# A change to a kernel

A Trainium2 kernel in Tile. Each change is traced through the code before it is run; then its result is given, and at the end why.

## The inputs

From the reference program:

~~~python
D_MODEL = 1024
BATCH = 1
SEQ = 512
DEPTH = 2
N_MIXERS = 3
POOL_WINDOWS = (2, 4, 8, 16)
POOL_GROUPS = len(POOL_WINDOWS)
POOL_GROUP_DIM = D_MODEL // POOL_GROUPS
SGU_CHUNK = 128
SGU_WIDTH = D_MODEL
SGU_HEAD_DIM = 128
SGU_HEADS = SGU_WIDTH // SGU_HEAD_DIM
MLA_HEADS = 16
MLA_Q_LORA = 256
MLA_KV_LORA = 128
MLA_NOPE = 128
MLA_ROPE = 64
MLA_V = 128
ROPE_THETA = 10000.0
Q_BLOCK = 128
D_FF = 4 * D_MODEL
RMS_EPS = 1e-6
LN_EPS = 1e-5
MAX_POS_OFFSET = 4096
N_POOL_LAYERS = len(range(0, DEPTH, N_MIXERS))
N_SGU_LAYERS = len(range(1, DEPTH, N_MIXERS))
N_MLA_LAYERS = len(range(2, DEPTH, N_MIXERS))
kernel_name = 'hybrid_pool_sgu_mla_decoder'
~~~

The reference program's inputs, by name, type and shape:

~~~text
x: float32 [1, 512, 1024]
c: float32 [1, 1024]
positions: int32 [1, 512]
ada_w: float32 [2, 1024, 6144]
ada_b: float32 [2, 6144]
norm_mix_g: float32 [2, 1024]
norm_mlp_g: float32 [2, 1024]
pool_w: float32 [1, 4, 256, 256]
pool_scale: float32 [1, 1024]
sgu_w_in: float32 [1, 1024, 2048]
sgu_ln_g: float32 [1, 1024]
sgu_ln_b: float32 [1, 1024]
sgu_w_s: float32 [1, 8, 128, 128]
sgu_b_s: float32 [1, 8, 128]
sgu_w_out: float32 [1, 1024, 1024]
mla_w_dq_dkv: float32 [0, 1024, 448]
mla_q_norm_g: float32 [0, 256]
mla_kv_norm_g: float32 [0, 128]
mla_w_uq: float32 [0, 256, 3072]
mla_w_ukv: float32 [0, 128, 4096]
mla_w_o: float32 [0, 2048, 1024]
mlp_w1: float32 [2, 1024, 4096]
mlp_w2: float32 [2, 4096, 1024]
final_g: float32 [1024]
~~~

## The kernel

This version passes the check below. Parts that the changes do not touch are left out, as marked.

~~~python
from contextlib import ExitStack
import concourse.bass as bass
import concourse.tile as tile
from concourse import mybir
from concourse._compat import with_exitstack
F32 = mybir.dt.float32
F32R = mybir.dt.float32r
AF = mybir.ActivationFunctionType
ALU = mybir.AluOpType
PSUM = bass.MemoryType.PSUM
PE = mybir.EngineType.PE
P = 128
D = 1024
S = 512
KD = D // P
NT = S // P
HEADS = 8
RMS_EPS = 1e-6
LN_EPS = 1e-5
SWEEP = 7
LATE = 5
PAD = 8
UNDER = 16
RESET = 48
POPS = (3, 3, 3, 2, 2, 1, 1, 1)
PLAIN = [(0, 1, 0), (0, 1, 1), (1, 0, 0)]
LEAD = 4
EX = 12
EXW, EXE, EXP, LAG, AHEAD = 3, 1.75, 61, 3, 5
LINE = 128
V_C, V_ADAB, V_MIX, V_MLP, V_N = 0, 8, 104, 120, 136
def c_sc(n, k):
    return 24 * n + 2 * k
def c_sh(n, k):
    return 24 * n + 2 * k + 1
def c_g(n, k):
    return 24 * n + 16 + k
LOADS = """
    x m20 ag2 m22 m21 m23 gt11 pw2 gt10 m12 m10 m13 m11 m33 ag0 m01 pw1 m02 m00 m03 m32 m30 ag3 pw0 m31
    n11 pw3 raw0 n00 n21 n01 raw1
"""
WORK = """
    cab edge sq0 rowc sq2 sq3 sq1V rms m20 m22 rowp m21 m23 gt11 fin2 bandr gm2 win2 we2 gt10 pd2 win1 m12
    pr2 win3 m10 gc1 m11 bc1 ad21 m13 gm0 ad20 sm23 fin1 m33 we1 pd1 win0 m01 sm22 m02 m00 m03 pr1 ad10
    fin0 pd0 m32 gm3 m30 we0 pr0 m31 fin3 sm10 pd3 ad11 we3 sm21 sm11 hi0 pr3 sm20 ad00 sm13 sm12 sm01
    ad01 sm02 sm03 n00 tn2 sm00 tn0 ad30 s3 ad31 n01 sm30 sm31 sm33 sm32 td2 tot td0 tn3 nf0 n21 n11 tn1
    diag td3 td1 lo0
"""
GM = [0, 2, 3]
GT = [1]
BUSY = {"rowc": 10, "gm2": 7, "win2": 3, "gm3": 2, "rb": 2, "sweep": 4}
EARLY = 2
@with_exitstack
def decoder_kernel(ctx: ExitStack, tc: tile.TileContext, xtok, vecs, rows, fgrow, ada0, adag, ada1, pool_w, w1s, w1f, w1b, w2, w_v, w_u, w_o, wsT, lnp, bs, out):
    nc = tc.nc
    V, A, G, T = nc.vector, nc.scalar, nc.gpsimd, nc.tensor
    ctx.enter_context(tc.manual_schedule(engines={PE}))
    big = ctx.enter_context(tc.tile_pool(name="big", bufs=1))
    w4 = ctx.enter_context(tc.tile_pool(name="w4", bufs=3))
    wts = ctx.enter_context(tc.tile_pool(name="wts", bufs=5))
    cp = ctx.enter_context(tc.tile_pool(name="cp", bufs=1))
    sm = ctx.enter_context(tc.tile_pool(name="sm", bufs=3))
    ps = ctx.enter_context(tc.tile_pool(name="ps", bufs=4, space=PSUM))
    xz = ctx.enter_context(tc.tile_pool(name="xz", bufs=4, space=PSUM))
    ALL = slice(None)
    tok = [slice(P * t, P * t + P) for t in range(NT)]
    def shift(pool, words):
        if words % LINE:
            pool.tile([P, words % LINE], F32, name="shift", tag=f"shift{len(shifts)}", bufs=1)
            shifts.append(words)
    shifts = []
    def f32(t):
        return t.bitcast(F32)
    def bank(name, pool=None):
        pool = pool or ps
        t = pool.tile([P, S], F32, name=name, tag="mm" if pool is ps else "xz")
        if pool is ps:
            given.append(t)
        return t
    given = []
    def seeded(full, name, w):
        for t in reversed(given[-2:]):
            if any(t is u for u in full):
                full[:] = [u for u in full if u is not t]
                return t
        t = bank(name)
        T.matmul(t, w[:, 0:P], w[:, 0:S], start=True, stop=True, skip_group_check=True)
        return t
    vec = cp.tile([P, V_N], F32, name="vec")
    nc.sync.dma_start(vec, vecs)
    ones = cp.tile([P, P], F32, name="ones")
    V.memset(ones, 1.0)
    mhalf = cp.tile([P, 4], F32, name="mhalf")
    G.memset(mhalf, -0.5)
    ident = cp.tile([P, P], F32, name="ident")
    G.memset(ident, 0.0)
    G.affine_select(out=ident, in_=ident, compare_op=ALU.not_equal, fill=1.0, base=0, pattern=[[-1, P]], channel_multiplier=1)
    mods = [cp.tile([P, 48], F32, name=f"mods{i}") for i in range(2)]
    scl = [[cp.tile([P, KD], F32, name=f"scl{i}{n}") for n in range(2)] for i in range(2)]
    late = []
    def slot(tag, shape, name, dt=F32):
        pool = big if tag in ("P0", "P1", "P2", "P3", "R0", "R1", "R2", "S6", "S7") else late[0]
        return pool.tile(shape, dt, name=name, tag=tag)
    def hparts(tags):
        return [slot(t, [P, 2, 2, S], "hb", F32R) for t in tags]
# ... lines 106 to 109 left out
    cb = big.tile([P, D], F32, name="cb", tag="cb")
    gbs = [big.tile([P, D], F32, name="gb", tag="gb")]
    def X(t):
        return x_[t // 2][:, t % 2]
    def H(k, c):
        return h_[k // 2][:, 0, k % 2, c], h_[k // 2][:, 1, k % 2, c]
    def H2(k, c):
        return h_[k // 2][:, 0, :, c], h_[k // 2][:, 1, :, c]
    shift(sm, 64)
    def mod(i, c):
        return mods[i][:, c : c + 1]
    def raw4(src, name="raw"):
        r = w4.tile([P, D], F32, name=name, tag="w4")
        nc.sync.dma_start(r, src)
        return r
    def wtile(tag, dt=F32R):
        return wts.tile([P, D + 64], dt, name=tag, tag=tag)
    def wpair(at=0):
        return tuple(wtile(tag)[:, at : at + D] for tag in ("wh", "wl"))
    def split(r, n=1, at=0):
        h, l = wpair(at)
        for q in range(n):
            c = slice(D // n * q, D // n * (q + 1))
            A.activation(h[:, c], r[:, c], AF.Copy)
            V.tensor_tensor(l[:, c], r[:, c], f32(h[:, c]), ALU.subtract)
        return h, l
    def cut(hl_, *ix):
        return hl_[0][ix], hl_[1][ix]
    def mm3(o, w, m, first, last, two={}, **kw):
        (wh, wl), (mh, ml) = w, m
        for q, (a, b) in enumerate(((wl, mh), (wh, ml), (wh, mh))):
            at = two.get(q)
            for c in (slice(0, at), slice(at, None)) if at else (ALL,):
                T.matmul(o[:, c], a, b[:, c], start=first and q == 0 and not c.start, stop=last and q == 2 and c.stop is None, **kw)
    def finish_mods(i, b, pm):
        V.tensor_tensor(mods[i][:, 2 * b : 2 * b + 2], pm, vec[:, V_ADAB + 48 * i + 2 * b : V_ADAB + 48 * i + 2 * b + 2], ALU.add)
        n, q = divmod(b, 12)
        if q < 8:
            g0 = (V_MIX, V_MLP)[n] + 8 * i + q
            V.scalar_tensor_tensor(scl[i][n][:, q : q + 1], mod(i, 2 * b), 1.0, vec[:, g0 : g0 + 1], ALU.add, ALU.mult)
    pmv = {}
    def ada_tile(i, t, src, get):
        r = get()
        nc.sync.dma_start(r, src)
        ada_column(i, t, r)
    def ada_column(i, t, r, keep=lambda ins: ins):
        b, j = divmod(t, 2)
        if j == 0:
            pmv[i, b] = sm.tile([P, 2], F32, name="pmv", tag="pmv")
        keep(V.scalar_tensor_tensor(r, r, 1.0, cb, ALU.mult, ALU.mult, accum_out=pmv[i, b][:, j : j + 1]))
        if j == 1:
            finish_mods(i, b, pmv.pop((i, b)))
    def get4():
        return w4.tile([P, D], F32, name="ada", tag="w4")
    def ada_pair(i, b, src, tag):
        r = slot(tag, [P, 2, D], "ada")
        nc.sync.dma_start(r, src.rearrange("q p c -> p q c"))
        pm = sm.tile([P, 2], F32, name="pmv", tag="pmv")
        for j in range(2):
            V.scalar_tensor_tensor(r[:, j], r[:, j], 1.0, cb, ALU.mult, ALU.mult, accum_out=pm[:, j : j + 1])
        finish_mods(i, b, pm)
    dram = ctx.enter_context(tc.tile_pool(name="dram", bufs=1, space=bass.MemoryType.DRAM))
    def spread_cols(cols, name):
        po = bank("pb")[0:KD, 0:P]
        T.transpose(po, cols, ident)
        r = sm.tile([KD, P], F32, name="line", tag="line", bufs=1)
        A.activation(r, po, AF.Copy)
        line = dram.tile([KD, P], F32, name=name)
        G.dma_start(line, r)
        gbs[:] = [big.tile([P, D], F32, name="gb", tag="gb")]
        G.dma_start(gbs[0], line.rearrange("(o k) p -> o (k p)", o=1).to_broadcast([P, D]))
    xd = {}
    def spill(h):
        xd[h] = dram.tile([P, 2, D], F32, name=f"xd{h}")
        G.dma_start(xd[h], x_[h])
    def reload(h, tag):
        x_[h] = slot(tag, [P, 2, D], f"x{h}")
        nc.sync.dma_start(x_[h], xd[h])
    def power(v, n):
        r = sm.tile([P, n], F32, name="rr", tag=f"rr{n}")
        G.tensor_tensor(r, v, mhalf[:, 0:n], ALU.pow)
        return r
    def rsqrt(src, mul, eps, n):
        v = sm.tile([P, n], F32, name="rv", tag=f"rv{n}")
        V.tensor_scalar(v, src, mul, eps, ALU.mult, ALU.add)
        return power(v, n)
    with (
        tc.tile_pool(name="st", bufs=1) as st,
        tc.tile_pool(name="st2", bufs=2) as st2,
        tc.manual_schedule(engines={mybir.EngineType.DVE, mybir.EngineType.Activation, mybir.EngineType.SP}),
    ):
        row = st.tile([P, D], F32, name="row")
        for r in range(3):
            (nc.sync, nc.scalar)[r > 0].dma_start(row[32 * r : 32 * r + 1], rows[r : r + 1])
        W = P + 16
        band = st.tile([P, 2, 4, W], F32, name="band")
# ... lines 206 to 212 left out
        edge = st.tile([P, 16], F32, name="edge")
        for t in range(16):
            V.memset(edge[:, t : t + 1], 1.0 / (t + 1))
        def edges():
            for g in range(4):
                win = 2 << g
                m = band[:, 0, g, : win - 1]
                V.scalar_tensor_tensor(m, edge[:, : win - 1], float(win), m, ALU.mult, ALU.mult)
            m = band.rearrange("p n g w -> p (n g) w")[:, :, 0:P]
            V.tensor_tensor(m, m, ident.unsqueeze(1).to_broadcast([P, 8, P]), ALU.subtract)
        ss = cp.tile([P, NT], F32, name="ss")
        sqs = {e: st.tile([P, D], F32, name=f"sq{j}") for j, e in enumerate((V, A))}
        def squares(out, t, c, on):
            j = sqs[on][:, 0 : c.stop - c.start]
            if on is A:
                A.activation(j, X(t)[:, c], AF.Square, scale=D**-0.5, accum_out=out)
            else:
                V.scalar_tensor_tensor(j, X(t)[:, c], 1.0 / D, X(t)[:, c], ALU.mult, ALU.mult, accum_out=out)
        ca = st.tile([P, KD], F32, name="ca")
        A.activation(ca, vec[:, V_C : V_C + KD], AF.Silu)
        cab = st.tile([P, KD, P], F32, name="cab")
        psb = st.tile([P, D], F32, name="psb")
        def busy(name, o, what=None):
            what = cab.rearrange("p k c -> p (k c)") if what is None else what
            n = min(256, what.shape[-1])
            for _ in range(BUSY.get(name, 0)):
                T.matmul(o[:, 0:n], ones, what[:, 0:n], start=True, stop=True)
        def spread_row(o, r, f):
            for n in range(2):
                pc = bank("pc")
                if (r, n) == (0, 0):
                    busy("rowc", pc, ones)
                T.matmul(pc, ones[32 * r : 32 * r + 1, :], row[32 * r : 32 * r + 1, S * n : S * n + S], start=True, stop=True)
                A.activation(o[:, S * n : S * n + S], pc, f)
        bandr = st.tile([P, NT, 4, W], F32, name="bandr")
        rt = []
        def rms():
            v0 = sm.tile([P, NT], F32, name="rv4", tag="rv4")
            V.tensor_scalar(v0, ss, RMS_EPS, None, ALU.add)
            rt.append(power(v0, NT))
        def bands():
            for t in range(NT):
                A.activation(bandr[:, t], band[:, 1 if t else 0], AF.Copy, scale=rt[0][:, t : t + 1])
        slots = [(w4, "w4")] * 3 + [(wts, "wh"), (wts, "wl")] * 5
        tiles, taken, nslot = {}, {tag: [] for tag in ("w4", "wh", "wl")}, [0]
        queue = LOADS.split()
        pw = st.tile([P, KD, 256], F32, name="pw")
        def places(name):
            kind = name.rstrip("0123456789")
            if kind == "n" and int(name[1]) > 1:
                return slots[0:1]
            return [slots[(nslot[0] + j) % len(slots)] for j in range({"ag": 2, "m": 1, "gt": 1, "n": 1}.get(kind, 0))]
        def load(name):
            kind, d = name.rstrip("0123456789"), [int(c) for c in name if c.isdigit()]
            for j, (pool, tag) in enumerate(places(name)):
                r = pool.tile([P, D], F32, name="ada", tag=tag) if pool is w4 else wtile(tag, F32)[:, 0:D]
                src = {"ag": lambda g: adag[GM.index(g), j], "m": lambda g, q: ada0[4 * g + q], "gt": lambda g, q: ada0[32 + 2 * GT.index(g) + q], "n": lambda k, q: ada0[16 + 2 * k + q]}[kind]
                nc.sync.dma_start(r, src(*d))
                tiles[name, j] = r, tag, len(taken[tag])
                taken[tag].append(False)
                nslot[0] += kind != "n" or d[0] <= 1
            if kind == "x":
                for t in range(NT):
                    nc.sync.dma_start(X(t), xtok[t])
            elif kind == "pw":
                c = slice(2 * d[0], 2 * d[0] + 2)
                nc.sync.dma_start(pw[:, c], pool_w[:, c])
            elif kind == "raw":
                sweep_load(d[0])
        def loads():
            def free(pool, tag):
                bufs = 3 if pool is w4 else 5
                return len(taken[tag]) < bufs or taken[tag][-bufs]
            while queue and all(free(*at) for at in places(queue[0])):
                load(queue.pop(0))
        def take(name, j=0):
            r, tag, n = tiles.pop((name, j))
            taken[tag][n] = True
            return r
        def column(name, out):
            r = take(name)
            V.scalar_tensor_tensor(r, r, 1.0, cb, ALU.mult, ALU.mult, accum_out=out)
        b0 = st.tile([P, KD], F32, name="b0")
        pm4 = [sm.tile([P, 4], F32, name="pm4", tag=f"pm4{g}", bufs=1) for g in range(4)]
        pmg = [sm.tile([P, 2], F32, name="pmg", tag=f"pmg{g}", bufs=1) for g in range(4)]
        def m(g, j):
            column(f"m{g}{j}", pm4[g][:, j : j + 1])
        def fin(g):
            win = 2 << g
            c, k = slice(4 * g, 4 * g + 4), slice(2 * g, 2 * g + 2)
            V.tensor_tensor(mods[0][:, c], pm4[g], vec[:, V_ADAB + c.start : V_ADAB + c.stop], ALU.add)
            V.scalar_tensor_tensor(scl[0][0][:, k], mods[0][:, c.start : c.stop : 2], 1.0, vec[:, V_MIX + k.start : V_MIX + k.stop], ALU.add, ALU.mult)
            sh = mods[0][:, c.start + 1 : c.stop : 2]
            V.scalar_tensor_tensor(b0[:, k], sh, win * (1.0 / win), sh, ALU.mult, ALU.subtract)
        pgs, dgs = {}, {}
        def gm(g):
            po = pgs[g] = bank("pg", xz)[:, 0:256]
            busy(f"gm{g}", po)
            for j in range(2):
                r = take(f"ag{g}", j).rearrange("p (k c) -> p k c", k=4)
                for k in range(4):
                    T.matmul(po, cab[:, 4 * j + k], r[:, k], start=(j + k == 0), stop=False)
            T.matmul(po, ones[32:33, :], row[32:33, 256 * g : 256 * g + 256], start=False, stop=True)
        def gt(g, j):
            column(f"gt{g}{j}", pmg[g][:, j : j + 1])
        def gc(g):
            pm = pmg[g]
            dg = dgs[g] = st2.tile([P, 2, P], F32, name="dgg", tag="dgg")
            V.tensor_tensor(pm, pm, vec[:, V_ADAB + c_g(0, 2 * g) : V_ADAB + c_g(0, 2 * g) + 2], ALU.add)
            for j in range(2):
                A.activation(dg[:, j], ident, AF.Copy, scale=pm[:, j : j + 1])
        def bc(g):
            pgs[g] = bank("pg", xz)[:, 0:256]
            T.matmul(pgs[g], ones, dgs.pop(g), start=True, stop=True)
        def we(g):
            gp = st2.tile([P, 256], F32, name="gp", tag="gp")
            V.tensor_tensor(gp, pgs.pop(g), psb[:, 256 * g : 256 * g + 256], ALU.mult)
            c = slice(2 * g, 2 * g + 2)
            V.tensor_tensor(pw[:, c], pw[:, c], gp.unsqueeze(1).to_broadcast([P, 2, 256]), ALU.mult)
        pqs, pds, pos = {}, {}, {}
        def windows(g):
            for k in (2 * g, 2 * g + 1):
                po = pqs[k] = bank("pq")
                if k % 2 == 0:
                    busy(f"win{g}", po)
                for t in range(NT):
                    n = P if t == NT - 1 else W
                    T.matmul(po[:, P * t : P * t + n], X(t)[:, P * k : P * k + P], bandr[:, t, g, 0:n], start=(t == 0), stop=(t == NT - 1), skip_group_check=True)
        def pooled(g):
            for k in (2 * g, 2 * g + 1):
                pds[k] = st2.tile([P, S], F32, name="pd", tag=f"pd{k % 2}")
                A.activation(pds[k], pqs.pop(k), AF.Identity, bias=b0[:, k : k + 1], scale=scl[0][0][:, k : k + 1])
        def product(g):
            for h in range(2):
                po = pos[g, h] = bank("po", xz).rearrange("p (t c) -> p t c", t=2)
                for q in range(2):
                    t = 2 * h + q
                    for j in range(2):
                        T.matmul(po[:, q], pds[2 * g + j][:, P * t : P * t + P], pw[:, 2 * g + j], start=(j == 0), stop=(j == 1))
        def xf(k):
            return h32[k // 4][:, k % 4]
        ssg = st.tile([P, NT, 4], F32, name="ssg")
        def add(g, h):
            c = slice(256 * g, 256 * g + 256)
            V.tensor_tensor(x_[h][:, :, c], x_[h][:, :, c], pos.pop((g, h)), ALU.add)
        def sums_of(g, t, on=A):
            squares(ssg[:, t, g : g + 1], t, slice(256 * g, 256 * g + 256), on)
        pxs = {}
        def turn(g):
            for k in (2 * g, 2 * g + 1):
                pxs[k] = bank("px")
            for h in range(2):
                for k in (2 * g, 2 * g + 1):
                    for t in (2 * h, 2 * h + 1):
                        T.transpose(pxs[k][:, P * t : P * t + P], X(t)[:, P * k : P * k + P], ident)
        def turned(g):
            for k in (2 * g, 2 * g + 1):
                A.activation(xf(k), pxs.pop(k), AF.Copy)
        wk = {}
        pm2 = {}
        def n_(k, j):
            if k not in pm2:
                pm2[k] = sm.tile([P, 2], F32, name="pm2", tag="pmv")
            column(f"n{k}{j}", pm2[k][:, j : j + 1])
        def n_fin(k):
            for q in range(2):
                c, b = c_sc(1, k) + q, V_ADAB + c_sc(1, k) + q
                A.activation(mod(0, c), pm2[k][:, q : q + 1], AF.Identity, bias=vec[:, b : b + 1])
            g = vec[:, V_MLP + k : V_MLP + k + 1]
            A.activation(scl[0][1][:, k : k + 1], mod(0, c_sc(1, k)), AF.Identity, scale=g, bias=g)
        def sweep_load(k):
            r = st2.tile([P, D], F32, name="raw", tag="raw")
            nc.sync.dma_start(r[:, 0 : P * SWEEP], w1s[k])
            wk[k] = [r[:, 0 : P * SWEEP]]
        def sweep_hi(k):
            wk[k] += [t[:, 0 : P * SWEEP] for t in wpair()]
            A.activation(wk[k][1], wk[k][0], AF.Copy)
        def sweep_lo(k):
            V.tensor_tensor(wk[k][2], wk[k][0], f32(wk[k][1]), ALU.subtract)
        s3 = sm.tile([P, NT], F32, name="s3", tag="s3", bufs=1)
        diag = st.tile([P, NT, P], F32, name="diag")
        rbs = []
        def sum3():
            V.tensor_reduce(s3, ssg[:, :, 0:3], mybir.AxisListType.X, ALU.add)
            V.tensor_scalar(s3, s3, RMS_EPS, None, ALU.add)
        def tot():
            V.tensor_tensor(s3, s3, ssg[:, :, 3], ALU.add)
            rt.append(power(s3, NT))
        def spread_norms():
            rbs.append(bank("rb", xz))
            busy("rb", rbs[0])
            for t in range(NT):
                r = rt[1][:, t : t + 1]
                if t % 2:
                    V.tensor_scalar(diag[:, t], ident, r, None, ALU.mult)
                else:
                    A.activation(diag[:, t], ident, AF.Copy, scale=r)
                T.matmul(rbs[0][:, tok[t]], ones, diag[:, t], start=True, stop=True)
        def norm_hi(k):
            t = xf(k)
            V.scalar_tensor_tensor(t, t, scl[0][1][:, k : k + 1], rbs[0], ALU.mult, ALU.mult)
            A.activation(H(k, ALL)[0], t, AF.Identity, bias=mod(0, c_sh(1, k)))
        def norm_lo(k):
            h, l = H(k, ALL)
            V.scalar_tensor_tensor(l, xf(k), mod(0, c_sh(1, k)), f32(h), ALU.add, ALU.subtract)
        def norm_out(k):
            A.activation(xf(k), xf(k), AF.Identity, bias=mod(0, c_sh(1, k)))
        work = dict(
            rowc=lambda: spread_row(cb, 0, AF.Silu),
            rowp=lambda: spread_row(psb, 2, AF.Copy),
            cab=lambda: V.tensor_copy(cab, ca.unsqueeze(2).to_broadcast([P, KD, P])),
            sq=lambda t, on=A: squares(ss[:, t : t + 1], t, slice(0, D), on),
            sm=sums_of, rms=rms, edge=edges, bandr=bands, m=m, n=n_, nf=n_fin, fin=fin, gm=gm, gt=gt, gc=gc, bc=bc, we=we,
            win=windows, pd=pooled, pr=product, ad=add, tn=turn, td=turned, s=lambda _: sum3(), tot=tot,
            diag=spread_norms, hi=sweep_hi, lo=sweep_lo,
        )
        loads()
        for op in WORK.split():
            on_v, op = op.endswith("V"), op.rstrip("V")
            kind, d = op.rstrip("0123456789"), [int(c) for c in op if c.isdigit()]
            work[kind](*d, *([V] if on_v else []))
            loads()
        sweep = [bank("po", xz) for _ in range(SWEEP - 4)] + [bank("po") for _ in range(4)]
        busy("sweep", sweep[0])
        for k in range(KD):
            norm_hi(k)
            if k + 1 < KD:
                queue += [n for n in (f"n{k + 1}0", f"raw{k + 1}", f"n{k + 1}1") if n not in LOADS]
                loads()
                if f"n{k + 1}0" not in WORK:
                    n_(k + 1, 0)
                norm_lo(k)
                sweep_hi(k + 1)
                if f"n{k + 1}1" not in WORK:
                    n_(k + 1, 1)
                n_fin(k + 1)
                sweep_lo(k + 1)
            else:
                norm_lo(k)
            norm_out(k)
            if k == KD - 2:
                spill(0)
                spill(1)
            (xh, xl), (wh, wl) = H(k, ALL), wk[k][1:]
            fs = [slice(P * f, P * f + P) for f in range(SWEEP)]
            for f in range(EARLY):
                T.matmul(sweep[f], wl[:, fs[f]], xh, start=(k == 0), stop=False)
                T.matmul(sweep[f], wh[:, fs[f]], xh, start=False, stop=False)
            for f in range(EARLY):
                T.matmul(sweep[f], wh[:, fs[f]], xl, start=False, stop=(k == KD - 1))
            for f in range(EARLY, SWEEP):
                mm3(sweep[f], ((wh[:, fs[f]], wl[:, fs[f]])), (xh, xl), k == 0, k == KD - 1)
    late.append(ctx.enter_context(tc.tile_pool(name="late", bufs=1)))
    shift(late[0], PAD)
    ORDER = (1, 5, 6, 3, 2, 7)
    IN_X = (1, 6, 7, 4)
    CHAIN = {5: (0, 1), 6: (1, 1), 4: (1, 0)}
    TAKES = {1: (0, 0), 2: (0, 0), 6: (0, 1), 3: (0, 1), 5: (1, 1), 7: (1, 1), 4: (1, 0)}
    first, half = slice(0, 256), slice(256, 512)
    def minus(o, p, q):
        V.tensor_tensor(o, p, q, ALU.subtract)
    def parts(o, a):
        A.activation(o[0], a, AF.Copy)
        V.tensor_tensor(o[1], a, f32(o[0]), ALU.subtract)
    class Sums:
        def __init__(self):
            self.of = {1: lambda k: H(k, first), 2: lambda k: H(4 + k, first), 4: lambda k: H(4 + k, half), 7: lambda k: H(k, half)}
        def step(self, n):
            def a(r, j):
                return h32[j][:, :, 256 * r : 256 * r + 256]
            def operand(m, tag):
                t = slot(tag, [P, 2, 4, 256], "as", F32R)
                self.of[m] = lambda k: (t[:, 0, k], t[:, 1, k])
                return t[:, 0], t[:, 1]
# ... lines 487 to 499 left out
    def mlp(i, extra, units, final):
        GS = ["S0", "S1", "S4", "S5", "S2", "S3", "S6", "S7"] if i == 0 else ["S4", "S5", "S6", "S7", "P2", "P0", "P3", "P1"]
        YS = ["P0", "P1"] if i == 0 else ["S0", "S1"]
        XT = ["P2", "P3"] if i == 0 else ["S2", "S3"]
        TS = ["T0", "T2", "R2", "T1"]
        gs, ys, asums = {}, {}, Sums()
        def G_(c, r, j):
            at = c // 2, r, j
            if at not in gs:
                gs[at] = slot(GS[4 * at[0] + 2 * r + j], [P, 2, 4, 256], "g")
            return gs[at][:, c % 2]
        def y(t, dh):
            if t // 2 not in ys:
                ys[t // 2] = slot(YS[t // 2], [P, 2, D], "y")
            return ys[t // 2][:, t % 2, S * dh : S * dh + S]
        def square(t):
            A.activation(t, t, AF.Square)
        def put(f, po):
            c, q = divmod(f, 8)
            j, p = divmod(q, 4)
            with tc.high_priority():
                for r in range(2):
                    A.activation(G_(c, r, j)[:, p], po[:, 256 * r : 256 * r + 256], AF.Relu)
        def squares(f):
            c, q = divmod(f, 8)
            j, p = divmod(q, 4)
            for r in range(2):
                square(G_(c, r, j)[:, p])
        def f_prep(u):
            return split(raw4(w1f[u - SWEEP]))
        def f_run(u, w):
            po = bank("po")
            wv = w[0].rearrange("p (k c) -> p k c", k=KD), w[1].rearrange("p (k c) -> p k c", k=KD)
            for k in range(KD):
                mm3(po, cut(wv, ALL, k), H(k, ALL), k == 0, k == KD - 1)
            put(u, po)
            squares(u)
        blks = {}
        def chain(c):
            for q in range(2):
                t = blks[c, q, 0, 0] = slot(f"T{c % 2}{q}", [P, D], f"ch{c}{q}q")
                nc.sync.dma_start(t, w1b[i, 2 * c + q, 0, 0])
        spare = []
        def in_gb(c, j, r, n):
            return ((r, n) == (1, 0) and (i, c, j) != (1, 0, 0)) or (r, n, j) == (1, 1, 1) and (i == 1 and c < 2 or (i, c) == (0, 1))
        def blk(c, j, r, n):
            if (c, j, r, n) not in blks:
                if in_gb(c, j, r, n):
                    assert spare.pop(0) == (c, j, r, n)
                    t = blks[c, j, r, n] = gbs.pop() if gbs and i == 0 else big.tile([P, D], F32, name=f"raw{c}{j}{r}{n}q", tag="gb")
                    nc.sync.dma_start(t, w1b[i, 2 * c + j, r, n])
                else:
                    blks[c, j, r, n] = raw4(w1b[i, 2 * c + j, r, n], f"raw{c}{j}{r}{n}q")
            return blks[c, j, r, n]
        more = {}
        ss_ = [u for k, u in units if k == "s"]
        def s_prep(u):
            c, j, m = u
            def b(r, n):
                return blk(c, j, r, n)
            def add(o, r, n):
                G.dma_start(o, w1b[i, 2 * c + j, r, n], accum_op=ALU.add)
            t = b(0, 0)
            if m in (5, 6):
                V.tensor_tensor(t, t, b(*CHAIN[m]), ALU.add)
            if m == 5:
                add(b(0, 1), 1, 1)
            wb = b(1, 1) if m == 3 else b(1, 0) if m == 2 else b(0, 1) if m == 7 else t
            w = split(wb, 1, RESET if m == 1 else UNDER)
            if m == 6:
                add(t, *CHAIN[4])
            for at in more.get(u, ()):
                blk(*at)
            if spare and (u == ss_[0] or in_gb(c, j, *{2: (1, 0), 3: (1, 1)}.get(m, (0, 0)))):
                blk(*spare[0])
            return w
        XS, ZS, WS, full = {}, {}, {}, []
        def s_run(u, w):
            c, j, m = u
            banks = XS if m in IN_X else WS if m == 2 else ZS
            start, stop = m in (1, 5) or m == 2 and (i, c, j) in PLAIN, m in (4, 3, 2)
            if start:
                banks[c, j] = bank(f"b{c}{j}{m}q", xz if m in IN_X else ps)
            po = banks[c, j].rearrange("p (a t) -> p a t", a=2)
            wv = w[0].rearrange("p (k c) -> p k c", k=4), w[1].rearrange("p (k c) -> p k c", k=4)
            for f in range(2):
                for k in range(4):
                    mm3(po[:, f], cut(wv, ALL, k, slice(P * f, P * f + P)), asums.of[m](k), start and f + k == 0, stop and f + k == 4, skip_group_check=True)
            r, n = TAKES[m]
            t = G_(c, r, j)[:, 2 * n : 2 * n + 2]
            with tc.high_priority():
                if m == 1 and (i, c, j) not in PLAIN:
                    WS[c, j] = seeded(full, f"b{c}{j}2q", w[0])
                    A.activation(WS[c, j], XS[c, j], AF.Copy)
                elif m in (1, 6, 5):
                    A.activation(t, po, AF.Copy)
                elif m == 2 and (i, c, j) in PLAIN:
                    V.tensor_tensor(t, t, po, ALU.add)
                elif m == 3:
# ... lines 599 to 601 left out
                else:
                    A.activation(t, po, AF.Relu)
            if m in (3, 7) or m == 2 and (i, c, j) in PLAIN:
                A.activation(t, t, AF.Relu)
            if m in (2, 3):
                full.append(banks[c, j])
            if m in (2, 3, 7, 4):
                square(t)
        ts, b2 = {}, {}
        def t_load(c):
            if c == 2:
                t = slot("R2", [P, 2, D], "bt")
                ts[c] = [t[:, q] for q in range(2)]
            else:
                ts[c] = [slot(f"{TS[c]}{q}", [P, D], "bt") for q in range(2)]
            for q in range(2):
                nc.sync.dma_start(ts[c][q], piece(c, 0, 0, q))
        def piece(c, r, n, q):
            return w2[i, c, r, n][:, 2 * q : 2 * q + 2].rearrange("p a b -> p (a b)")
        def b_load(c):
            t = slot(XT[c % 2], [P, 2, D], "b")
            b2[c] = [t[:, q] for q in range(2)]
            for q in range(2):
                nc.sync.dma_start(b2[c][q], piece(c, 1, 1, q))
        turn = []
        def p_prep(u):
            c, m = u
            def q(r, j):
                return G_(c, r, j)
# ... lines 631 to 637 left out
            elif m == 7:
                V.scalar_tensor_tensor(a, a, -1.0, q(1, 1), ALU.mult, ALU.subtract)
            turn.append(u)
            o = slot(f"R{len(turn) % 2}", [P, 2, 4, 2, P], "o", F32R)
            parts((o[:, 0].rearrange("p a h t -> p a (h t)"), o[:, 1].rearrange("p a h t -> p a (h t)")), a)
            if m == 1 and c not in ts:
                t_load(c)
            if m == 3 and c not in b2:
                b_load(c)
            nxt = {1: CHAIN[5], 5: CHAIN[6], 6: CHAIN[4], 3: (0, 1)}.get(m)
            w = []
            for q in range(2):
                r = raw4(piece(c, 1, 0, q)) if m == 2 else (b2 if m in (3, 7) else ts)[c][q]
                w.append(split(r))
                if nxt:
                    G.dma_start(r, piece(c, *nxt, q), accum_op=ALU.add)
            if m == 7 and c + 2 < 4:
                b_load(c + 2)
            return (o[:, 0], o[:, 1]), w
        XB, ZB, WB = {}, {}, {}
        def p_run(u, ready):
            c, m = u
            o, w = ready
            banks = XB if m in IN_X else WB if m == 2 else ZB
            start, stop = c == 0 and m in (1, 5), c == 3 and m in (4, 3, 2)
            if start:
                for hf in range(2):
                    banks[hf] = bank("pm", xz)
            end = m == 4 and c == 3
            if not end:
                for q in range(2):
                    for n, (a, b) in enumerate(((0, 0), (1, 0), (0, 1))):
                        for p in range(2):
                            for hf in range(2):
                                T.matmul(banks[hf], o[a][:, 2 * q + p, hf], w[q][b][:, S * p : S * p + S], start=start and q + n + p == 0, stop=stop and q + n + p == 4, skip_group_check=True)
            for n in range(8) if end else ():
                p, hf = n % 4, n // 4
                wv = cut(w[p // 2], ALL, slice(S * (p % 2), S * (p % 2) + S))
                if i and hf:
                    continue
                mm3(banks[hf], cut(o, ALL, p, hf), wv, False, p == 3, skip_group_check=True)
                if p == 3 and hf == 0:
                    final(2, 0, 0, S, banks[0], None)
            if end:
                if i == 0:
                    final(3, 0, 0, S, banks[1], None)
                else:
                    for n in range(2):
                        cs = slice(256 * n, 256 * n + 256)
                        for p in range(4):
                            wv = cut(w[p // 2], ALL, slice(S * (p % 2) + cs.start, S * (p % 2) + cs.stop))
                            mm3(banks[1][:, cs], cut(o, ALL, p, 1), wv, False, p == 3, skip_group_check=True)
                        final(3, 0, cs.start, 256, banks[1][:, cs], None)
                return
            if c < 3:
# ... lines 693 to 703 left out
                    continue
                yt = y(t, dh)
                if m in (5, 6):
                    with tc.high_priority():
                        A.activation(yt, banks[hf], AF.Copy, scale=-1.0 if m == 6 else 1.0)
                else:
                    with tc.high_priority():
                        V.tensor_tensor(yt, yt, banks[hf], ALU.subtract if m == 7 else ALU.add)
        def sum_up(t, dh):
            final(t, dh, 0, S, y(t, dh) if dh else WB[t], None)
        run_ = {"f": f_run, "s": s_run, "p": p_run}
        prep = {"f": f_prep, "s": s_prep, "p": p_prep}
        calls = dict(sum=sum_up, tl=t_load, bl=b_load, cl=chain, a=asums.step, put=put, sq=squares, xl=lambda h: reload(h, XT[h]))
        items = {"f": 1, "s": 1, "p": 2}
        need = {}
        for n, (c, j, m) in enumerate(ss_):
            for at in {2: [(c, j, 1, 0)], 5: [(c, j, 0, 1)], 6: [(c, j, 1, 1)]}.get(m, []):
                need.setdefault(at, n)
        spare[:] = [at for at in need if in_gb(*at)]
        for at, n in need.items():
            if not in_gb(*at):
                more.setdefault(ss_[max(n - LEAD, 0)], []).append(at)
        real = [n for n, (k, u) in enumerate(units) if k in prep]
        ready = {}
        for n, (kind, u) in enumerate(units):
            if kind in calls:
                calls[kind](*u)
                continue
            if kind == "x":
                u()
                continue
            x = real.index(n)
            s = 0
            for m in real[x:]:
                s += items[units[m][0]]
                if s > AHEAD and m != n:
                    break
                if m not in ready:
                    ready[m] = prep[units[m][0]](units[m][1])
            run_[kind](u, ready[n])
            for f in extra.get(x, ()):
                f()
    sums = {}
    def gated(t, c0, n, src, y=None):
        tmp = sm.tile([P, S], F32, name="tmp", tag="tmp", bufs=2)[:, 0:n]
        xt = X(t)[:, c0 : c0 + n]
        if y is not None:
            V.tensor_tensor(y, y, src, ALU.add)
        V.tensor_tensor(tmp, src if y is None else y, gbs[0][:, c0 : c0 + n], ALU.mult)
        V.tensor_tensor(xt, xt, tmp, ALU.add)
        pair, cs = sums.setdefault(t // 2, (sm.tile([P, 2, 4], F32, name="sums", tag=f"sums{t // 2}", bufs=1), ([], [])) if t // 2 not in sums else None)
        s, cs = pair[:, t % 2], cs[t % 2]
        cs.append(c0)
        o = s[:, len(cs) - 1 : len(cs)]
        if len(cs) == 3:
# ... lines 759 to 761 left out
    def total(t):
        s = sums[t // 2][0][:, t % 2]
        V.tensor_scalar(s[:, 3:4], s[:, 0:1], s[:, 1:2], RMS_EPS, ALU.add, ALU.add)
        return s
    def roots(hf, one=False):
        pair = sums.pop(hf)[0]
        v = sm.tile([P, 2], F32, name="rv", tag="rv2")
        if one:
            r = sm.tile([P, 2], F32, name="rr", tag="rr2")
# ... lines 771 to 774 left out
        with tc.high_priority():
            V.scalar_tensor_tensor(v, pair[:, :, 0], RMS_EPS, pair[:, :, 1], ALU.add, ALU.add)
            r, r1 = power(v, 2), sm.tile([P, 2], F32, name="r1", tag="r1")
            tc.keep_in_program_order(V.tensor_copy(r1, r))
        return r1
    def normed(hf, i, n, rr=None):
        xs = []
        rr = roots(hf, n == 1) if rr is None else rr()
        x2 = slot(f"R{hf}", [P, 2, D], "xs") if n else None
        for r in range(2):
            t = x2[:, r] if n else w4.tile([P, D], F32, name="xs", tag="w4")
            A.activation(t, X(2 * hf + r), AF.Copy, scale=rr[:, r : r + 1])
            xs.append(t)
        c = slice(256 * hf, 256 * hf + 256)
        if (i, n, hf) == (1, 0, 0):
# ... lines 790 to 793 left out
        for k in range(0, KD, 2):
# ... lines 795 to 798 left out
            tt = h32[k // 4][:, k % 4 : k % 4 + 2, c] if i and n else sm.tile([P, 2, 256], F32, name="tt", tag="tmp", bufs=2)
            for q in range(2):
                a, b = scl[i][n][:, k + q : k + q + 1], mod(i, c_sh(n, k + q))
                if q or n:
                    A.activation(tt[:, q], px[:, 256 * q : 256 * q + 256], AF.Identity, bias=b, scale=a)
                else:
                    V.tensor_scalar(tt[:, q], px[:, 0:256], a, b, ALU.mult, ALU.add)
            if (i, n, hf) != (1, 1, 1):
                parts(H2(k, c), tt)
    def s_units(c, j, ms=ORDER):
        return [("s", (c, j, m)) for m in ms]
    def rest(*at):
        us = s_units(*at, ORDER[1:])
        for g in range(2 * at[0] + at[1] + 1, 8):
            at, last = divmod(g, 2), at
            us += s_units(*at, (1,)) + s_units(*last, (4,)) + s_units(*at, ORDER[1:] if g < 7 else (5, 6, 3, 7, 2))
        return us + s_units(*at, (4,))
    def p_units(*sums):
        us = [("p", (c, m)) for m in (1, 5, 6) for c in range(4)]
        us += [("p", u) for u in ((0, 3), (1, 3), (1, 2), (0, 7), (1, 7), (2, 3), (3, 3), (2, 2), (2, 7), (3, 7), (3, 2))]
        us.insert(5, ("p", (0, 2)))
        after(us, ("p", (1, 6)), ("bl", (0,)), ("bl", (1,)))
        us += [("p", (c, 4)) for c in range(4)]
        after(us, ("p", (2, 2)), ("xl", (0,)))
        after(us, ("p", (2, 7)), ("xl", (1,)))
        after(us, ("p", (3, 7)), ("sum", (0, 1)), ("sum", (1, 1)))
        for at, t, dh in sums:
            after(us, ("p", at), ("sum", (t, dh)))
        return us
    def after(us, at, *what):
        n = us.index(at) + 1
        us[n:n] = what
    def spread(i, name):
        return lambda: spread_cols(mods[i][:, c_g(1, 0) : c_g(1, 0) + KD], name)
    def columns(cols, when, first=()):
        extra = {}
        for n, (i, t, src, tag) in enumerate(cols):
            r = []
            def fetch(src=src, tag=tag, r=r):
                r.append(slot(tag, [P, D], "ada") if tag else get4())
                tc.keep_in_program_order(nc.sync.dma_start(r[0], src))
            def column(i=i, t=t, r=r):
                ada_column(i, t, r[0], tc.keep_in_program_order)
            extra.setdefault(first[n] if tag and n < len(first) else int(when(n)), []).append(fetch)
            extra.setdefault(int(when(n)) + (LAG if tag else 2), []).insert(0, column)
        return extra
    cols = [(0, 40 + q, ada1[q]) for q in range(8)] + [(1, q, ada1[8 + q]) for q in range(16)]
    cols = [(*c, f"T2{n % 2}" if n < 8 + EX else None) for n, c in enumerate(cols)]
    ex = columns(cols, lambda n: EXW + EXE * n if n < 8 + EX else EXP + n - 8 - EX, (1, 2,))
    us = [("cl", (1,)), ("cl", (2,))] + [("put", (f, sweep[f])) for f in (3, 0, 1, 2, 4, 5, 6)] + [("f", 7), ("a", (0,))]
    us += s_units(1, 0, (1, 2)) + [("a", (1,)), ("sq", (0,)), ("sq", (1,))] + s_units(1, 1, (1, 2)) + [("a", (2,)), ("sq", (2,)), ("sq", (3,))] + s_units(1, 0, (5, 6)) + [("a", (3,)), ("sq", (4,)), ("sq", (5,)), ("sq", (6,))]
    us += s_units(1, 0, (3, 7)) + s_units(1, 1, (5,)) + s_units(1, 0, (4,)) + s_units(1, 1, (6, 3, 7)) + s_units(2, 0, (1,)) + s_units(1, 1, (4,)) + [("cl", (3,))]
    us += rest(2, 0)
    after(us, ("s", (3, 1, 3)), ("tl", (0,)))
    us += p_units(((3, 2), 0, 0), ((3, 2), 1, 0), ((1, 4), 2, 1), ((1, 4), 3, 1))
    rr = []
    after(us, ("p", (1, 4)), ("x", lambda: normed(0, 1, 0, rr.pop)))
    after(us, ("p", (0, 4)), ("x", lambda: rr.append(roots(0))))
    after(us, ("p", (1, 5)), ("x", spread(0, "gain0")))
    mlp(0, ex, us, lambda t, dh, c0, n, src, y: gated(t, S * dh + c0, n, src, y))
    def blocks(src):
        w = [split(raw4(src[q].rearrange("p a b -> p (a b)"))) for q in range(4)]
        return lambda k: cut(w[k // 2], ALL, slice(S * (k % 2), S * (k % 2) + S))
    v2 = [slot(f"P{r}", [P, 2, D], "v") for r in range(2)]
    vt = [v2[t // 2][:, t % 2].rearrange("p (a b) -> p a b", a=2) for t in range(NT)]
    lnt = [slot(f"T0{n}", [P, D], "lnt") for n in range(2)]
    wb = [slot(f"T1{n}", [P, HEADS, P], "wsbs") for n in range(2)]
    for n in range(2):
        nc.sync.dma_start(lnt[n], lnp[D * n : D * n + D].rearrange("(o a) -> o a", o=1).to_broadcast([P, D]))
    nc.sync.dma_start(wb[0], wsT)
    nc.sync.dma_start(wb[1], bs.rearrange("(o a b) -> o a b", o=1, a=HEADS).to_broadcast([P, HEADS, P]))
    G.affine_select(
        out=wb[0], in_=wb[0], compare_op=ALU.is_ge, fill=0.0, base=0, pattern=[[0, HEADS], [1, P]], channel_multiplier=-1
    )
    for ch in range(2):
        wv = blocks(w_v[ch])
        for hf in range(2):
            ts = (2 * hf, 2 * hf + 1)
            pos = {t: bank("po", xz) for t in ts}
            for k in range(KD):
                for t in ts:
                    mm3(pos[t], H(k, tok[t]), wv(k), k == 0, k == KD - 1)
                if k == LATE and (ch, hf) == (0, 0):
                    with tc.high_priority():
                        normed(1, 1, 0)
            for t in ts:
                A.activation(vt[t][:, ch], pos[t], AF.Gelu)
    for t in range(NT):
        v = vt[t]
        stt = sm.tile([P, 2, V.BN_STATS_DIM], F32, name="stt", tag="stt")
        for ch in range(2):
            V.bn_stats(stt[:, ch, :], v[:, ch])
        ag = sm.tile([P, V.BN_AGGR_DIM], F32, name="ag", tag="ag")
# ... lines 892 to 902 left out
    def do_u(n):
        for q in range(n, min(n + 3, KD)):
            if q not in wu:
                if q % 2 == 0:
                    ur[q // 2] = slot(("R1", "R2")[q // 2 % 2], [P, 2, D], "ur")
                    nc.sync.dma_start(ur[q // 2], w_u[q : q + 2].rearrange("q p c -> p q c"))
                wu[q] = split(ur[q // 2][:, q % 2])
        po = bank("po")
        wv = wu[n][0].rearrange("p (k c) -> p k c", k=KD), wu[n][1].rearrange("p (k c) -> p k c", k=KD)
# ... lines 912 to 915 left out
        for _ in range(POPS[n]):
            ex.pop(0)()
    def do_mix(hd):
        po = bank("po", xz)
        ch, c0 = hd // 4, P * (hd % 4)
        for t in range(NT):
            T.matmul(po[:, tok[t]], vt[t][:, ch, c0 : c0 + P], wb[0][:, hd], start=True, stop=True)
        p4 = po.rearrange("p (a b) -> p a b", a=4)
        V.tensor_tensor(p4, p4, wb[1][:, hd, :].unsqueeze(1).to_broadcast([P, 4, P]), ALU.add)
# ... lines 925 to 930 left out
        gt[hd] = h, l
    for op in "u0 u1 u2 u3 m0 u4 m1 m2 u5 m3 m4 u6 m5 u7 m6 m7".split():
        (do_u if op[0] == "u" else do_mix)(int(op[1]))
    for dh in range(2):
        wo = blocks(w_o[dh])
        early = 6 if dh == 0 else KD
        pos = {}
        for t, ks in ((0, range(early)), (1, range(early)), (0, range(early, KD)), (1, range(early, KD)), (2, range(KD)), (3, range(KD))):
            if t not in pos:
                pos[t] = bank("po", xz)
            for k in ks:
                mm3(pos[t], cut(gt[k], ALL, tok[t]), wo(k), k == 0, k == KD - 1)
            if ex and (dh or t > 1 or ks.start):
                ex.pop(0)()
            if KD - 1 in ks:
                gated(t, S * dh, S, pos[t])
                if dh == 1 and t == 2:
                    normed(0, 1, 1)
                    spill(0)
    fgb = []
    def load_fg():
        fgb.append(big.tile([P, D], F32, name="fgb", tag="cb"))
        nc.sync.dma_start(fgb[0], fgrow.rearrange("(o a) -> o a", o=1).to_broadcast([P, D]))
    def out_rows(t):
        r = power(total(t)[:, 3:4], 1)
        for j in range(2):
            c = slice(S * j, S * j + S)
            V.scalar_tensor_tensor(X(t)[:, c], X(t)[:, c], r, fgb[0][:, c], ALU.mult, ALU.mult)
            nc.sync.dma_start(out[t, :, j], X(t)[:, c])
    done, r2 = [], []
    def last1(t, dh, c0, n, src, y):
        if t < 2 or dh:
            gated(t, S * dh + c0, n, src, y)
            done.append(t)
            if done.count(t) == 2:
                out_rows(t)
            elif t == 3:
                V.tensor_tensor(X(t)[:, S:D], X(t)[:, S:D], fgb[0][:, S:D], ALU.mult)
            return
        with tc.manual_schedule(engines={mybir.EngineType.DVE, mybir.EngineType.Activation, mybir.EngineType.SP}):
            gated(t, S * dh + c0, n, src, y)
            done.append(t)
            if done.count(3) < 2:
                return
            xa, xt = X(2), X(3)
            if done.count(3) == 2:
                r2.append(power(total(2)[:, 3:4], 1))
                V.tensor_tensor(xa[:, 0:S], xa[:, 0:S], fgb[0][:, 0:S], ALU.mult)
                A.activation(xa[:, 0:S], xa[:, 0:S], AF.Copy, scale=r2[0])
# ... lines 980 to 993 left out
    def h_late():
        for k in (4, 6):
            parts(H2(k, slice(256, 512)), h32[1][:, k - 4 : k - 2, 256:512])
    def second():
        with tc.high_priority():
            normed(1, 1, 1)
        spill(1)
    us = [("cl", (0,)), ("cl", (1,))] + s_units(0, 0, (1,)) + s_units(0, 1, (1,)) + s_units(0, 0, (2,)) + [("x", second), ("a", (0,))] + s_units(0, 1, (2,)) + [("a", (1,)), ("x", h_late)] + s_units(1, 0, (1,)) + s_units(1, 1, (1,)) + s_units(1, 0, (2,)) + [("a", (2,))] + s_units(1, 1, (2,)) + [("a", (3,))]
    for m in (5, 6, 3, 7):
        us += [("s", (0, j, m)) for j in range(2)]
    us += [("s", (1, 0, 5)), ("s", (0, 0, 4)), ("s", (1, 1, 5)), ("s", (0, 1, 4)), ("cl", (2,))]
    for m in (6, 3, 7):
        us += [("s", (1, j, m)) for j in range(2)]
    us += [("s", (2, 0, 1)), ("s", (1, 0, 4))] + rest(2, 0)
    after(us, ("s", (2, 0, 5)), ("s", (1, 1, 4)), ("cl", (3,)))
    after(us, ("s", (2, 1, 4)), ("x", load_fg))
    after(us, ("s", (3, 1, 3)), ("tl", (0,)))
# ... lines 1011 to 1013 left out
def _ada_columns():
    tiles = []
    for n in range(2):
        sh, sc, g = (8 * (3 * n + m) for m in range(3))
        for k in range(KD):
            tiles += [sc + k, sh + k]
        tiles += [g + k for k in range(KD)]
    return tiles
def _lay_out(inp):
    import numpy as np
    def f(name):
        return np.asarray(inp[name], dtype=np.float32)
    def cols(v):
        return v.reshape(-1, P).T
    def fmajor(w, ct):
        return w.reshape(KD, P, -1, ct).transpose(2, 1, 0, 3).reshape(-1, P, KD * ct)
    def halves(w):
        return w.reshape(4, 2, P, 2, S).transpose(3, 0, 2, 1, 4)
# ... lines 1032 to 1058 left out
def kernel(**inputs):
# ... lines 1060 to 1063 left out
    for name, a in _lay_out(inputs).items():
        arrays[f"in_{name}"] = a
        args.append(nc.dram_tensor(f"in_{name}", a.shape, mybir.dt.from_np(a.dtype), kind="ExternalInput").ap())
    args.append(nc.dram_tensor("out_0", (4, P, 2, S), F32, kind="ExternalOutput").ap())
# ... lines 1068 to 1073 left out
~~~

## The check

Each version is built for the chip and then run in the instruction-level simulator with its race detector on. The run must end, and the outputs must be finite and agree with the reference within bounds. A version can fail by a data race, a semaphore race, a deadlock, NaN or inf, wrong values, a read of memory that it has not written, or a refusal by the build. The simulator fills memory that was never written with NaN and refuses most reads of bytes that still belong to an earlier tile. Tile gives a tile its slot at its first write; tiles of one tag take their slots in the order in which the code first writes them, while other ready work may be reordered; a deadlock over slots is found when the kernel is built.

## Change 1, to the kernel above

~~~diff
--- before.py
+++ after.py
@@ -37,18 +37,18 @@
     return 24 * n + 16 + k
 LOADS = """
     x m20 ag2 m22 m21 m23 gt11 pw2 gt10 m12 m10 m13 m11 m33 ag0 m01 pw1 m02 m00 m03 m32 m30 ag3 pw0 m31
-    n11 pw3 raw0 n00 n21 n01 raw1
+    pw3 raw0 n00 n01 n10 n11 raw1
 """
 WORK = """
     cab edge sq0 rowc sq2 sq3 sq1V rms m20 m22 rowp m21 m23 gt11 fin2 bandr gm2 win2 we2 gt10 pd2 win1 m12
     pr2 win3 m10 gc1 m11 bc1 ad21 m13 gm0 ad20 sm23 fin1 m33 we1 pd1 win0 m01 sm22 m02 m00 m03 pr1 ad10
-    fin0 pd0 m32 gm3 m30 we0 pr0 m31 fin3 sm10 pd3 ad11 we3 sm21 sm11 hi0 pr3 sm20 ad00 sm13 sm12 sm01
-    ad01 sm02 sm03 n00 tn2 sm00 tn0 ad30 s3 ad31 n01 sm30 sm31 sm33 sm32 td2 tot td0 tn3 nf0 n21 n11 tn1
-    diag td3 td1 lo0
+    fin0 pd0 sm20 sm21 sm10 sm11 m32 gm3 ad11 m30 we0 pr0 sm12 sm13 m31 fin3 pd3 we3 hi0 ad00 pr3 ad01
+    sm00 sm01 sm02 n00 tn0 sm03 tn2 ad30 lo0 ad31 sm30 sm31 sm33V s3 sm32 td0 tot tn1 diag td2 tn3 n01 nf0
 """
+WORK0 = "td1 td3"
 GM = [0, 2, 3]
 GT = [1]
-BUSY = {"rowc": 10, "gm2": 7, "win2": 3, "gm3": 2, "rb": 2, "sweep": 4}
+BUSY = {"rowc": 10, "gm2": 7, "win2": 3, "rb": 1, "sweep": 1}
 EARLY = 2
 @with_exitstack
 def decoder_kernel(ctx: ExitStack, tc: tile.TileContext, xtok, vecs, rows, fgrow, ada0, adag, ada1, pool_w, w1s, w1f, w1b, w2, w_v, w_u, w_o, wsT, lnp, bs, out):
@@ -427,23 +427,27 @@
             diag=spread_norms, hi=sweep_hi, lo=sweep_lo,
         )
         loads()
-        for op in WORK.split():
-            on_v, op = op.endswith("V"), op.rstrip("V")
-            kind, d = op.rstrip("0123456789"), [int(c) for c in op if c.isdigit()]
-            work[kind](*d, *([V] if on_v else []))
-            loads()
+        def run(ops):
+            for op in ops.split():
+                on_v, op = op.endswith("V"), op.rstrip("V")
+                kind, d = op.rstrip("0123456789"), [int(c) for c in op if c.isdigit()]
+                work[kind](*d, *([V] if on_v else []))
+                loads()
+        run(WORK)
         sweep = [bank("po", xz) for _ in range(SWEEP - 4)] + [bank("po") for _ in range(4)]
         busy("sweep", sweep[0])
         for k in range(KD):
             norm_hi(k)
+            if k == 0:
+                run(WORK0)
             if k + 1 < KD:
                 queue += [n for n in (f"n{k + 1}0", f"raw{k + 1}", f"n{k + 1}1") if n not in LOADS]
                 loads()
-                if f"n{k + 1}0" not in WORK:
+                if f"n{k + 1}0" not in WORK + WORK0:
                     n_(k + 1, 0)
                 norm_lo(k)
                 sweep_hi(k + 1)
-                if f"n{k + 1}1" not in WORK:
+                if f"n{k + 1}1" not in WORK + WORK0:
                     n_(k + 1, 1)
                 n_fin(k + 1)
                 sweep_lo(k + 1)
@@ -725,6 +729,16 @@
                 more.setdefault(ss_[max(n - LEAD, 0)], []).append(at)
         real = [n for n, (k, u) in enumerate(units) if k in prep]
         ready = {}
+        def hand(on):
+            if on:
+                by_hand.append(tc.manual_schedule(engines={mybir.EngineType.DVE, mybir.EngineType.Activation}))
+                by_hand[0].__enter__()
+            else:
+                by_hand.pop().__exit__(None, None, None)
+        def ahead(kind, u):
+            ready[units.index((kind, u))] = prep[kind](u)
+        by_hand = []
+        calls.update(hand=hand, w=ahead)
         for n, (kind, u) in enumerate(units):
             if kind in calls:
                 calls[kind](*u)
@@ -845,9 +859,13 @@
     cols = [(0, 40 + q, ada1[q]) for q in range(8)] + [(1, q, ada1[8 + q]) for q in range(16)]
     cols = [(*c, f"T2{n % 2}" if n < 8 + EX else None) for n, c in enumerate(cols)]
     ex = columns(cols, lambda n: EXW + EXE * n if n < 8 + EX else EXP + n - 8 - EX, (1, 2,))
-    us = [("cl", (1,)), ("cl", (2,))] + [("put", (f, sweep[f])) for f in (3, 0, 1, 2, 4, 5, 6)] + [("f", 7), ("a", (0,))]
-    us += s_units(1, 0, (1, 2)) + [("a", (1,)), ("sq", (0,)), ("sq", (1,))] + s_units(1, 1, (1, 2)) + [("a", (2,)), ("sq", (2,)), ("sq", (3,))] + s_units(1, 0, (5, 6)) + [("a", (3,)), ("sq", (4,)), ("sq", (5,)), ("sq", (6,))]
-    us += s_units(1, 0, (3, 7)) + s_units(1, 1, (5,)) + s_units(1, 0, (4,)) + s_units(1, 1, (6, 3, 7)) + s_units(2, 0, (1,)) + s_units(1, 1, (4,)) + [("cl", (3,))]
+    us = [("hand", (True,)), ("cl", (1,)), ("w", ("f", 7)), ("w", ("s", (1, 0, 2))), ("a", (0,)), ("w", ("s", (1, 0, 1))), ("put", (3, sweep[3])), ("a", (1,)), ("put", (4, sweep[4]))]
+    us += [("put", (0, sweep[0])), ("w", ("s", (1, 1, 1))), ("put", (1, sweep[1])), ("put", (2, sweep[2])), ("put", (5, sweep[5])), ("put", (6, sweep[6])), ("w", ("s", (1, 1, 2))), ("cl", (2,))]
+    us += [("a", (2,)), ("f", 7), ("w", ("s", (1, 0, 5))), ("a", (3,)), ("s", (1, 0, 1)), ("w", ("s", (1, 0, 6))), ("s", (1, 0, 2)), ("w", ("s", (1, 0, 3)))]
+    us += [("sq", (0,)), ("sq", (1,)), ("s", (1, 1, 1)), ("w", ("s", (1, 0, 7))), ("sq", (2,)), ("sq", (3,)), ("s", (1, 1, 2)), ("w", ("s", (1, 1, 5)))]
+    us += [("sq", (4,)), ("sq", (5,)), ("sq", (6,)), ("s", (1, 0, 5)), ("w", ("s", (1, 0, 4))), ("s", (1, 0, 6)), ("w", ("s", (1, 1, 6))), ("s", (1, 0, 3))]
+    us += [("w", ("s", (1, 1, 3))), ("s", (1, 0, 7)), ("w", ("s", (1, 1, 7))), ("s", (1, 1, 5)), ("w", ("s", (2, 0, 1))), ("s", (1, 0, 4)), ("w", ("s", (1, 1, 4))), ("cl", (3,))]
+    us += [("s", (1, 1, 6)), ("s", (1, 1, 3)), ("hand", (False,)), ("s", (1, 1, 7)), ("s", (2, 0, 1)), ("s", (1, 1, 4))]
     us += rest(2, 0)
     after(us, ("s", (3, 1, 3)), ("tl", (0,)))
     us += p_units(((3, 2), 0, 0), ((3, 2), 1, 0), ((1, 4), 2, 1), ((1, 4), 3, 1))
~~~

### Trace

1. The diff in order.
 - `LOADS`: drops `n21`, adds `n10`, reorders the tail. It touches the `w4`/`wh`/`wl` slots.
 - `WORK`: reorders the tail, puts `sm33` on VectorE, and moves `td1 td3` to `WORK0`, which touches the `px` banks of `ps`.
 - `BUSY`: fewer dummy matmuls.
 - The WORK loop becomes `run`; `WORK0` runs after `norm_hi(0)`.
 - `mlp`: `hand` puts VectorE and ScalarE in program order; `w` (`ahead`) fills `ready` early. This touches `w4`, `gb` and `wh`/`wl`.
 - The first `us` list: new positions for `cl`, `a`, `put`, `sq`, with explicit preparations.

2. Does the new `LOADS` give each column a tile in time? `slots` has 13 entries. Counting `nslot`: m20 0, ag2 1-2, m22 3, m21 4, m23 5, gt11 6, gt10 7, m12 8, m10 9, m13 10, m11 11, m33 12. Then ag0 takes 0-1, m01 2, m02 3, m00 4, m03 5, m32 6, m30 7, ag3 8-9, m31 10, n00 11 (`wh`), n01 12 (`wl`), n10 0 and n11 1 (`w4`). `free` for n00 looks five back in `wh` at m11, for n01 at m33, for n10 and n11 at the two ag0 halves. All are taken by `gm0` and `m33`, so every load is queued well before `hi0`.

3. Untracked pairs from `wpair()` follow: `hi0` is the 11th `wh` and `wl`, succeeding m02 and m00, both read earlier in `WORK`. The next pairs succeed m03/m32, m30 and ag3's first half, then ag3's second half and m31, then n00/n01. All are consumed before those splits.

4. Loop columns: `if f"n{k + 1}0" not in WORK + WORK0`. Neither n10 nor n11 is in the strings, so k=0 takes both, already loaded. At k=1 the queue gains n20, raw2, n21. n20 looks three back in `w4` at m01, n21 at n10; both are taken. At k=2, n30 looks at n11 and n31 at n20. At k=7 nothing is fetched. `raw2` needs raw0 released, and `lo0` is in `WORK`. No missing key arises.

5. Reordered sums. `s3` reads `ssg[:, :, 0:3]`. Before it stand sm00-03, sm10-13 and sm20, 21, 22, 23. sm10/sm11 follow `ad10`, sm12/sm13 follow `ad11`, sm00/sm01 follow `ad00`, sm02/sm03 follow `ad01`. sm30, 31, 33 and 32 follow `ad30`/`ad31` and precede `tot`. `sm33V` strips to kind `sm`, arguments 3, 3, V; the squares branch uses VectorE's own scratch. Every element is written before its reader.

6. PSUM slots in the WORK tail. In `xz`: at `gm3` the live tiles are pg0, pos(1,1), pg3. `pr0` follows `ad11` and `we0`; `pr3` follows `we3` and `ad00`; `rb` follows both `ad3`. At most four are live. In `ps`: tn0 and tn2 succeed the windows, with pd0 and pd3 earlier; tn1 follows td0, tn3 follows td2. Four `px` banks (tn1, tn3) then remain live when `sweep` is created.

7. Does `sweep[3..6]` wait on a later instruction? Creation takes no slot; the first write is the matmul in k=0, which the code puts after `run(WORK0)`. td1 and td3 follow ScalarE's `H(0)` activation, which needs only td0, `nf0` and `rb`; all come earlier. `busy("sweep", sweep[0])` touches an `xz` bank. xf(2) is first read at k=2, after td1. No cycle.

8. The unit bookkeeping. Runnable order is f7, 101, 102, 111, 112, 105, 106, 103, 107, 115, 104, 116, 113, 117, 201, 114 (digits c, j, m), as before, so `ss_`, `extra` and the sequence in `given` stand. `ahead` finds the index by equality. At f7 the window of five (`AHEAD`) is 101 to 112, all ready. At s101 it adds 105, prepared just before; each later run finds its fifth prepared, up to 114 at s116. At s113, 205 is prepared in the loop. No unit is prepared twice.

9. Preparation order differs once: 102 before 101. Data: m=2 splits `b(1, 0)`, m=1 splits `t`; the in-place add to `t` comes at 105. Values stay intact.

10. The `spare` list starts (1,0,1,0), (1,1,1,0), (1,1,1,1), (2,0,1,0). Preparing 102 pops the first through `b(1, 0)`, then its tail condition pops (1,1,1,0). Preparing 101 has `u == ss_[0]` and pops (1,1,1,1). 112 pops (2,0,1,0), 113 pops (2,1,1,0). `blk` always takes `spare[0]`, so the assertion holds. Prefetch now runs one tile further ahead.

11. Tag `gb` has one buffer. The (1,1,1,1) load now stands before the split of 112 that frees (1,1,1,0), and (2,0,1,0) stands before 116 and 113 read (1,1,1,1). Can this lock? `hand` fixes only DVE and Activation; SP is not in the set, so the waiting load may be passed by other ready DMAs. Along the fixed ScalarE order, 112, 113, 202 each read a tile whose slot comes from an earlier split. The chain is acyclic. One reservation: `tc.keep_in_program_order(nc.sync.dma_start(r[0], src))` marks some SP loads. Were those also bound behind an unmarked waiting `gb` load, the columns on VectorE could close a cycle; nothing printed binds them so.

12. `w4` (three buffers): f7's raw, (1,0,1,1), (1,0,0,1); then (1,1,0,1) at 105 succeeds f7's; (2,0,0,1) at 113 comes after 103. In order.

13. `wh`/`wl` (five buffers): f7, 102, 101, 111, 112 fill them. 105 waits on f7's matmuls, 106 on 101's, 103 on 102's, 107 on 111's, 115 on 112's. In each case the freeing run precedes the split in code. f7's matmuls need an `mm` bank freed by an earlier `put`.

14. `cl` 3 rewrites T10/T11 and follows `w` of (1,1,4), the last split of chunk 1. `cl` 2 precedes `w` of (2,0,1). Accumulating DMAs wait as before: 106 reads before `add(t, ...)`, 104 splits after.

15. The `a` steps keep order 0-3. `step` is partly left out. Operands stored in `self.of` serve up to c=3, so one cannot take another's slot in the single-buffered pool. Their first readers come later. `sq` 0-6 follow their `put`, long before the `p` units. `hand` is entered once and left once.

16. Engines: added ops are known ScalarE copies, VectorE arithmetic and matmuls into PSUM. The Trainium skill's PSUM page says two engines on one bank and quadrant collide unless ordered; Tile still draws those edges, and no bank is shared in a new way.

17. Forecast: no certain fault was met. The riskiest new access is the early (1,1,1,1) load into `gb`; it is closed by `engines={mybir.EngineType.DVE, mybir.EngineType.Activation}`, which leaves SP free to defer it. If that fails, the failure would be a slot deadlock at the build. A pass is expected.

Verdict before the run: it passes the check (chance of passing: 70 in 100).

### Result

The version deadlocked.

~~~text
DeadlockException: Deadlock detected!
Tile fgb_6255 (needed by I-6256, InstDMACopy from kernel.py::971) is waiting for a slot of tag 'cb' of pool 'big' (bufs=1); all of that tag's slots are held by cb_104.
Tile b_2862 (needed by I-2863, InstDMACopy from kernel.py::629) is waiting for a slot of tag 'P2' of pool 'big' (bufs=1); all of that tag's slots are held by hb_97.
Tile b_2865 (needed by I-2866, InstDMACopy from kernel.py::629) is waiting for a slot of tag 'P3' of pool 'big' (bufs=1); all of that tag's slots are held by hb_98.
Tile bt_2322 (needed by I-2324, InstDMACopy from kernel.py::622) is waiting for a slot of tag 'T00' of pool 'late' (bufs=1); all of that tag's slots are held by ch20q_948.
Tile bt_2323 (needed by I-2325, InstDMACopy from kernel.py::622) is waiting for a slot of tag 'T01' of pool 'late' (bufs=1); all of that tag's slots are held by ch21q_950.
Tile bt_2464 (needed by I-2465, InstDMACopy from kernel.py::622) is waiting for a slot of tag 'R2' of pool 'big' (bufs=1); all of that tag's slots are held by as_905.
Tile o_2326 (needed by I-2327, InstActivation from kernel.py::479) is waiting for a slot of tag 'R1' of pool 'big' (bufs=1); all of that tag's slots are held by as_954.
Tile bt_2504 (needed by I-2506, InstDMACopy from kernel.py::622) is waiting for a slot of tag 'T10' of pool 'late' (bufs=1); all of that tag's slots are held by ch30q_1345.
Tile o_2392 (needed by I-2393, InstActivation from kernel.py::479) is waiting for a slot of tag 'R0' of pool 'big' (bufs=1); all of that tag's slots are held by as_921.
Tile raw2110q_1244 (needed by I-1245, InstDMACopy from kernel.py::554) is waiting for a slot of tag 'gb' of pool 'big' (bufs=1); all of that tag's slots are held by raw2010q_946.
Tile raw2111q_1522 (needed by I-1523, InstDMACopy from kernel.py::123) is waiting for a slot of tag 'w4' of pool 'w4' (bufs=3); all of that tag's slots are held by raw2001q_1242, raw2011q_1279, raw2101q_1486.
[cut]
~~~

## Trying a fix

Step 11's reservation: the wait of `raw2110q_1244` on `raw2010q_946` is the unmarked `gb` load, likely holding a marked column fetch behind it. The `u == ss_[0]` branch, now reached after 102's prefetch, runs one load ahead; dropping it in `mlp(0)` restores the distance and keeps the new order.

~~~diff
--- before.py
+++ after.py
@@ -575,5 +575,5 @@
             for at in more.get(u, ()):
                 blk(*at)
-            if spare and (u == ss_[0] or in_gb(c, j, *{2: (1, 0), 3: (1, 1)}.get(m, (0, 0)))):
+            if spare and (i and u == ss_[0] or in_gb(c, j, *{2: (1, 0), 3: (1, 1)}.get(m, (0, 0)))):
                 blk(*spare[0])
             return w
~~~

Preparing 102 now fetches (1,0,1,0) itself and then (1,1,1,0); 112, 113 and 202 fetch (1,1,1,1), (2,0,1,0) and (2,1,1,0). Each load then follows the split that frees `gb`, so code order alone satisfies it. The pops still match `spare`, and `mlp(1)` is unchanged. The remaining risk is a second cycle or race in the hand-ordered region, in part through left-out lines of `step`; a pass is likelier. Chance of passing: 80 in 100.

The patched version passed the check.

The pass confirms that the longer lead of the `gb` loads was at fault; the patched version was not run on a chip. It does not prove the marked fetch as the closing edge, which the try gave as likely. The patch cures the order for the check and adds no order of its own. It gives up only the extra lead in the first MLP. Putting 101's `w` entry before 102's is another place to mend, untested.

## Why change 1 failed

The rule comes from the messages and the setting: a slot passes on only after its tile is released, and tiles of one tag are first written in code order. Before the change `ss_[0]` was also the first `s` unit prepared, so `u == ss_[0]` started the list at a lead of one, and each `gb` load stood after the split that freed its slot. No fixed instruction could then stand after a waiting load and before that split.

On a chip. The build stops while the instructions are being ordered, so no program exists and nothing reaches a chip.

The trace in hindsight. Step 11 went wrong. It saw the early loads and the one buffer, then closed with "SP is not in the set, so the waiting load may be passed by other ready DMAs". That ordinary SP loads can be passed does not settle the loads marked `tc.keep_in_program_order`; the step raised this and set it aside with "nothing printed binds them so".

It also placed 202 "along the fixed ScalarE order". But `("hand", (False,))` stands before unit (1,1,7), and the split of (2,0,2) is prepared after it, so that chain does not fix when the slot is released. Step 10 correctly found that preparing 113 pops (2,1,1,0), yet step 11 stopped at (2,0,1,0). It did not set the (2,1,1,0) load against the later split of 202 and the marked columns between.

Step 17 named the right tag and the right failure, a slot deadlock at the build, but pointed at the (1,1,1,1) load instead of (2,1,1,0).

To carry over. When units are prepared in a new order, recount any prefetch list whose start is tied to the first unit: a load that is written before the read freeing its slot needs every order-fixed instruction between the two checked for a cycle.
